# A change to a kernel

A Trainium2 kernel in raw Bass. Each change is traced through the code before it is run; then its result is given, and at the end why.

## The inputs

From the reference program:

~~~python
D_MODEL = 1024
BATCH = 1
SEQ = 256
DEPTH = 2
DEC_BATCH = 8
DEC_SEQ = 8
PAST_LEN = 2048
PAGE_SIZE = 128
GM_WIDTH = 1024
GM_GROUPS = 4
GM_GROUP_DIM = GM_WIDTH // GM_GROUPS
GM_CHUNK = 128
HG_HEADS = 8
HG_DK = 128
HG_DV = 128
HG_WIDTH = HG_HEADS * HG_DK
HG_CHUNK = 64
D_FF = 2816
N_EXPERTS = 8
TOP_K = 2
D_FF_EXPERT = 2816
N_DENSE = (DEPTH + 1) // 2
N_MOE = DEPTH // 2
IN_COLS = 2 * GM_WIDTH + 4 * HG_WIDTH + 2 * D_MODEL
EPS = 1e-6
kernel_name = "hybrid_gmlp_hgrn2_decoder_step"
_drawn_inputs = setup_inputs
def setup_inputs(seed: int = 0) -> dict:
    key = jax.random.key(seed)
    ks = jax.random.split(key, 40)
    nrm = lambda k, shape, s: jax.random.normal(k, shape, jnp.float32) * s
    d = D_MODEL
    return {
        "x_prompt": nrm(ks[0], (BATCH, SEQ, d), 1.0),
        "x_sample": nrm(ks[1], (DEC_BATCH, DEC_SEQ, d), 1.0),
        "c_prompt": nrm(ks[2], (BATCH, d), 1.0),
        "c_sample": nrm(ks[3], (DEC_BATCH, d), 1.0),
        "state_hgrn": nrm(ks[4], (DEPTH, DEC_BATCH, HG_HEADS, HG_DK, HG_DV), 0.5),
        "w_in": nrm(ks[5], (DEPTH, d, IN_COLS), d ** -0.5),
        "gm_ln_w": 1.0 + nrm(ks[6], (DEPTH, GM_WIDTH), 0.02),
        "gm_ln_b": nrm(ks[7], (DEPTH, GM_WIDTH), 0.02),
        "gm_ws": nrm(ks[8], (DEPTH, GM_GROUPS, GM_CHUNK, GM_CHUNK), GM_CHUNK ** -0.5),
        "gm_bs": 1.0 + nrm(ks[9], (DEPTH, GM_GROUPS, GM_CHUNK), 0.02),
        "hg_lb_raw": nrm(ks[10], (DEPTH, HG_WIDTH), 0.5),
        "hg_norm_w": 1.0 + nrm(ks[11], (DEPTH, HG_DV), 0.02),
        "w_branch_a": nrm(ks[12], (DEPTH, GM_WIDTH, d), GM_WIDTH ** -0.5),
        "w_branch_b": nrm(ks[13], (DEPTH, HG_WIDTH, d), HG_WIDTH ** -0.5),
        "w_out": nrm(ks[14], (DEPTH, d, d), d ** -0.5),
        "w_ada": nrm(ks[15], (DEPTH, d, 6 * d), 0.5 * d ** -0.5),
        "b_ada": nrm(ks[16], (DEPTH, 6 * d), 0.02),
        "norm_pre_mix": 1.0 + nrm(ks[17], (DEPTH, d), 0.02),
        "norm_post_mix": 1.0 + nrm(ks[18], (DEPTH, d), 0.02),
        "norm_pre_ffn": 1.0 + nrm(ks[19], (DEPTH, d), 0.02),
        "norm_post_ffn": 1.0 + nrm(ks[20], (DEPTH, d), 0.02),
        "w_ffn_gate": nrm(ks[21], (N_DENSE, d, D_FF), d ** -0.5),
        "w_ffn_up": nrm(ks[22], (N_DENSE, d, D_FF), d ** -0.5),
        "w_ffn_down": nrm(ks[23], (N_DENSE, D_FF, d), D_FF ** -0.5),
        "w_router": nrm(ks[24], (N_MOE, d, N_EXPERTS), d ** -0.5),
        "b_router": nrm(ks[25], (N_MOE, N_EXPERTS), 0.01),
        "w_exp_gate": nrm(ks[26], (N_MOE, N_EXPERTS, d, D_FF_EXPERT), d ** -0.5),
        "w_exp_up": nrm(ks[27], (N_MOE, N_EXPERTS, d, D_FF_EXPERT), d ** -0.5),
        "w_exp_down": nrm(ks[28], (N_MOE, N_EXPERTS, D_FF_EXPERT, d), D_FF_EXPERT ** -0.5),
    }
def setup_inputs(seed=0):
    import zlib
    import numpy as np
    out = dict(_drawn_inputs(seed))
    spreads = {}
    factors = {'gm_ln_w': 7.736,
     'gm_ln_b': 8.885,
     'gm_bs': 10.394,
     'hg_norm_w': 3.793,
     'norm_post_mix': 2.731,
     'norm_post_ffn': 3.095,
     'b_router': 2.852}
    for name, (base, spread) in spreads.items():
        noise = np.random.default_rng([zlib.crc32(name.encode()), seed]).standard_normal(out[name].shape)
        drawn = base * np.exp(spread * noise) if base else spread * noise
        out[name] = __import__('jax').numpy.asarray(drawn.astype(out[name].dtype))
    for name, factor in factors.items():
        out[name] = (out[name] * factor).astype(out[name].dtype)
    return out
~~~

## The kernel

This version passes the check below. Parts that the changes do not touch are left out, as marked.

~~~python
from contextlib import ExitStack
import numpy as np
import concourse.bass as bass
from concourse import mybir
F32 = mybir.dt.float32
F32R = mybir.dt.float32r
I32 = mybir.dt.int32
U8 = mybir.dt.uint8
U32 = mybir.dt.uint32
ALU = mybir.AluOpType
ACT = mybir.ActivationFunctionType
AX = mybir.AxisListType
P = 128
D = 1024
KD = D // P
TP = 256
NS, LS = 8, 8
TS = NS * LS
T = TP + TS
SEQS = 1 + NS
TT = 3
# ... lines 22 to 30 left out
ADA_TILES = 6 * KD
EXTRA = 4
JOBS = NE + EXTRA
GROUPS = [(0, 512), (1024, 512), (2048, 384)]
GPAIRS = KD * len(GROUPS)
PAIRS = GPAIRS + KF // 2
HI_RING, RAW_RING = 5, 7
TQ = T // 4
AHEAD = 2
def side_units():
    units = {p: [] for p in range(PAIRS)}
    for d in range(KD):
        units[d + 2].append(("combine", d))
    for t, p in enumerate((10, 11, 18, 19, 26, 27)):
        units[p].append(("turn", t))
    units[13].append(("place", 0))
    units[16].append(("pick", 0))
    plan, number = {}, 0
    for p in range(PAIRS):
        plan[p] = [(number + i, what, k) for i, (what, k) in enumerate(units[p])]
        number += len(units[p])
    return plan, number
SIDE, JAUX = side_units()
assert JAUX % 2 == 0
FILLS = {28: 0, 30: 1}
HM_TILES = (2, 0, 1)
HM_BANKS = ((4, 5, 6), (2, 1, 4))
TABLE_PAIRS = {17: 0, 20: 1, 22: 2, 25: 3, 28: 4}
# ... lines 59 to 65 stand in the diff
def tile_at(t):
    c0, w = GROUPS[t // 2]
    return (c0 + w * (t % 2)) // P, w // P
TURNED = {tile_at(k)[0]: s for units in SIDE.values() for s, what, k in units if what == "turn"}
PARTS = ["f", "q", "v", "i", "u", "g", "A", "ga", "gb", "B", "O"]
COL = {"u": 0, "v": 1024, "q": 2048, "f": 3072, "i": 4096, "g": 5120, "ga": 6144, "gb": 7168}
RIDES = {("ga", 0): [(0, "o", 0), (9, "norm", 0)],
         ("ga", 1): [(0, "o", 1), (4, "within", 0), (9, "norm", 1)],
         ("ga", 2): [(0, "o", 2), (8, "read", 0), (9, "norm", 2), (11, "back", 0), (13, "step", 0), (15, "step", 1)],
         ("ga", 3): [(0, "o", 3), (8, "read", 1), (11, "back", 1), (13, "step", 2), (15, "step", 3), (15, "norm", 3)],
         ("gb", 0): [(0, "read", 2), (2, "read", 3), (8, "back", 2), (9, "back", 3),
                     (10, "step", 4), (12, "step", 5), (14, "step", 6), (15, "step", 7)],
         ("gb", 1): [(0, "read", 4), (2, "read", 5), (8, "back", 4), (9, "back", 5),
                     (10, "step", 8), (12, "step", 9), (14, "step", 10), (15, "step", 11)],
         ("gb", 2): [(0, "read", 6), (2, "read", 7), (8, "back", 6), (9, "back", 7), (10, "spread", 0), (11, "spread", 1),
                     (12, "step", 12), (13, "spread", 2), (14, "step", 13), (15, "spread", 3)],
         ("gb", 3): [(2, "norm", 4), (8, "spread", 4)]}
BY_M = [(m, k) for ks in (range(4), range(4, 8)) for m in range(2) for k in ks]
BY_K = [(m, k) for k in range(8) for m in range(2)]
ENDS_LAST = [(m, k) for ks in (range(4), range(4, 6), range(6, 8)) for m in range(2) for k in ks]
LASTS = {"o": 4, "within": 4, "read": 1, "back": 1, "step": 1, "norm": 1, "spread": 1}
BASE = {}
GU_BASE, DOWN_BASE = 44, 66
for _l in range(DEPTH):
    for _n, _p in enumerate(PARTS):
        BASE[_l, _p] = _l * 70 + 4 * _n
CHUNKS = 70 + 44
SH1, SC1, G1, SH2, SC2, G2 = range(6)
ADA_GROUPS = [(0, SC1), (0, SH1), (0, G1), (0, SH2), (0, SC2), (0, G2),
# ... lines 95 to 101 left out
def weight_units():
# ... lines 103 to 105 left out
    left = [(g, k) for g in range(FIRST_GROUPS, len(ADA_GROUPS)) if g not in PAUSE_GROUPS for k in range(0, KD, 2)]
# ... lines 107 to 125 left out
def mod_tile(l, kind):
    return ADA_GROUPS.index((l, kind)) % ADA_SLOTS * KD
def made_group(l, kind):
    return ADA_GROUPS.index((l, kind)) + 1
# ... lines 130 to 166 left out
def build(nc, a, out):
    ctx = ExitStack()
    with ctx:
        sems = {}
        def sem(name):
            if name not in sems:
                sems[name] = ctx.enter_context(nc.semaphore(name))
            return sems[name]
        low = (nc.sbuf_base + 31) // 32 * 32
        def at(name, shape, dt, offset):
            return nc.alloc_sbuf_tensor_at(name, shape, dt, offset=low + offset, align_bytes=16)
        RING = 0
        O_X = 73728
        O_H1 = O_X + 10240
        HLB = 4 * (KD * T + 64)
        O_H2 = O_H1 + 2 * HLB
# ... lines 183 to 185 left out
        O_I = O_K + 10240
# ... lines 187 to 201 left out
        H1H = at("h1h", [P, KD * T + 64], F32R, O_H1)
        H1L = at("h1l", [P, KD * T + 64], F32R, O_H1 + HLB)
# ... lines 204 to 226 left out
        PAUSE_O = [[O_I, O_I + 4096, O_I + 8192, O_V, O_F, O_F + 4096, O_F + 8192, O_V + 4096],
                   [O_H1, O_H1 + 4096, O_H1 + HLB, O_H1 + HLB + 4096, O_H2, O_H2 + 4096, O_H2 + HLB, O_H2 + HLB + 4096]]
# ... lines 229 to 233 left out
        PRH = at("prh", [P, KF, T], F32R, O_F)
        PRL = at("prl", [P, KF, T], F32R, O_F + 4 * KF * T)
        XTM = at("xtm", [P, TT, D], F32, O_I)
        CT = at("ct", [SEQS, D], F32, O_Q)
        VR = at("vr", [P, 2, P], F32, O_K)
        HMF = at("hmf", [P, TT, D], F32, O_H1)
        XG = at("xg", [P, D], F32, O_H1 + 12288)
        XEH = at("xeh", [P, KD, P], F32R, O_H1 + 24576)
        XEL = at("xel", [P, KD, P], F32R, O_H1 + 28672)
        HT2 = at("ht2", [P, KD, T], F32, O_I)
        GTH = at("gth", [P, KF, P], F32R, O_I)
        GTL = at("gtl", [P, KF, P], F32R, O_I + 11264)
        PM = at("pm", [P, TT, P], F32R, O_I + 22528)
        O_R = RING + 8 * D * RAW_RING
        WR = at("wr", [P, KD, NE], F32, O_R)
        BR = at("br", [P, NE], F32, O_R + 256)
        WC = at("wc", [P, TT, 2], F32, O_R + 2320)
        IW = at("iw", [P, 2], F32, O_R + 2352)
        IDX = at("idx", [P, 1], U32, O_R + 2368)
        SW = at("sw", [P, 1], F32, O_R + 304)
        SG = at("sg", [P, 2, 512], F32, O_R + 2560)
        YEL = at("yel", [P, D], F32R, O_R + 6656)
        YEH = at("yeh", [P, D], F32R, O_R + 10752)
        PTS = at("pts", [P, T], F32R, O_R + 14848)
        SPARE = at("spare", [P, 1], F32, O_R + 2304)
        R0 = O_R + 320
        LG = at("lg", [P, TT, NE], F32, R0)
        ZS = at("zs", [P, 2, TT], F32, R0)
# ... lines 262 to 268 stand in the diff
        S1 = at("s1", [P, TT, NE], F32, R0 + 320)
        S2 = at("s2", [P, TT, NE], F32, R0 + 416)
        SEL = at("sel", [P, TT, NE], F32, R0 + 512)
        WT = at("wt", [P, TT, NE], F32, R0 + 608)
        PR = at("pr", [P, TT, 4], F32, R0 + 704)
        POS = at("pos", [P, TT, NE], F32, R0 + 768)
        CNT = at("cnt", [P, 8, NE], F32, R0 + 864)
        POSJ = at("posj", [P, TT, JOBS + 1], F32, R0 + 1184)
        WJ = at("wj", [P, TT, JOBS + 1], F32, R0 + 1376)
        OH = at("oh", [P, 3, EXTRA, NE], F32, O_H1 + 16384)
        JT = at("jt", [P, EXTRA, TT, NE], F32, O_H1 + 16768)
        PRE = at("pre", [P, 3, 16], F32, O_H1 + 17152)
        JR = at("jr", [P, EXTRA, TT], F32, O_H1 + 17344)
        XI = at("xi", [1, 8], I32, R0 + 1824)
        XF = at("xf", [P, 8], F32, R0 + 1856)
        o = O_M
        CF = at("cf", [P, C_N], F32, o)
        CSF = at("csf", [P, KD, SEQS], F32, o + 7952)
        ROOT1 = at("root1", [P, 1], F32, o + 8288)
        EPST = at("epst", [P, 1], F32, o + 8304)
        MARK = at("mark", [P, 35], F32, o + 18656)
        CM = at("cm", [P, 8, P], U8, o + 2112)
        ONESR = at("ones", [P, P], F32R, o + 3136)
        ONES = ONESR[:, :].bitcast(F32)
        MOD = at("mod", [P, ADA_SLOTS * KD, SEQS], F32, o + 3648)
        ROWS = at("rows", [P, CW], F32, o + 5952)
        VEC = at("vec", [P, 2, P], F32, o + 7104)
        RST = at("rst", [P, 512], F32, o + 8416)
        KM = at("km", [P, HEADS, P], F32, o + 8416)
        WSTR = at("wstr", [P, G4, P], F32, o + 16096)
        RSTD = at("rstd", [P, 512], F32, o + 10464)
        AM = at("am", [P, KD, SEQS], F32, o + 12512)
        LB = at("lb", [P, DEPTH, KD], F32, o + 12800)
        OML = at("oml", [P, DEPTH, KD], F32, o + 12864)
        LT = at("lt", [P, 3, KD], F32, o + 12928)
        BP = at("bp", [P, HEADS, 2], F32, o + 13024)
        BS = at("bs", [P, HEADS, NS], F32, o + 13088)
        BN = at("bn", [P, TT, 12], F32, o + 13344)
# ... lines 307 to 312 stand in the diff
        assert low + o + 19300 <= nc.sbuf_usable_end, (low + o + 18656, nc.sbuf_usable_end)
        HD = nc.dram_tensor("h_rows", [T + 1, D], F32).ap()
        PS = ctx.enter_context(nc.psum_tensor("ps", [P, 8, 512], F32))
        ident = CF[:, C_ID:C_ID + P]
        wide = {}
        for l in range(DEPTH):
            for p in PARTS:
                src = {"A": a["w_branch_a"], "B": a["w_branch_b"], "O": a["w_out"]}.get(p, a["w_in"])
                wide[l, p] = (src[l].rearrange("(k p) n -> p k n", p=P), COL.get(p, 0))
        ada_src = [a["w_ada"][l].rearrange("(k p) n -> p k n", p=P) for l in range(DEPTH)]
        gate_src = a["w_ffn_gate"][0].rearrange("(k p) n -> p k n", p=P)
        up_src = a["w_ffn_up"][0].rearrange("(k p) n -> p k n", p=P)
        down_src = a["w_ffn_down"][0].rearrange("(k p) n -> p k n", p=P)
        raw_in = [sem(f"raw_in{n}") for n in range(RAW_UNITS)]
        first_in = [sem(f"first_in{n}") for n in range(KD)]
        hi_made, lo_made = sem("hi_made"), sem("lo_made")
        unit_used = sem("unit_used")
        psum_out = sem("psum_out")
        ada_made, rows_out, turned = sem("ada_made"), sem("rows_out"), sem("turned")
        aux_in, aux_out = sem("aux_in"), sem("aux_out")
        sq_made, sq_used, ms_made, std_made = sem("sq_made"), sem("sq_used"), sem("ms_made"), sem("std_made")
        dve_step = sem("dve_step")
        x_ready = sem("x_ready")
        operand = sem("operand")
        m_raw = [sem(f"m_raw{n}") for n in range(RAW_RING)]
        m_hi, m_lo, m_used = sem("m_hi"), sem("m_lo"), sem("m_used")
        gate_out, prod_made, y_made = sem("gate_out"), sem("prod_made"), sem("y_made")
        m_aux_in, m_aux_out, p_made, gt_hi = sem("m_aux_in"), sem("m_aux_out"), sem("p_made"), sem("gt_hi")
        m_tile, xe_in, xe_out, y_hi = sem("m_tile"), sem("xe_in"), sem("xe_out"), sem("y_hi")
        xe_hi, idx_made, xg_in, hd_stored = sem("xe_hi"), sem("idx_made"), sem("xg_in"), sem("hd_stored")
# ... lines 343 to 347 left out
        def hm_unit(i, h):
            t = HM_TILES[i]
            n = P if t < 2 else TS
            return HMF[0:n, t, 512 * h:512 * h + 512], PS[0:n, HM_BANKS[h][i], :]
# ... lines 352 to 362 left out
        def _(sp):
            def load_pause(s, n):
                l, kind = ADA_GROUPS[PAUSE_GROUPS[s]]
                sp.dma_start(PAUSE[s % 2][n][:, :].unsqueeze(1), ada_src[l][:, n:n + 1, kind * D:(kind + 1) * D])\
                    .then_inc(sem(f"pause_in{n // 4}"), 16)
            def load_unit(n):
                kind, what = UNITS[n]
                if kind == "ada":
                    g, k = what
                    l, part = ADA_GROUPS[g]
# ... lines 373 to 406 left out
            def load_job(job, e, first=False):
# ... lines 408 to 410 left out
                for n in range(PAIRS):
# ... lines 412 to 422 left out
                    if first and n == RAW_RING - 1:
                        for i, t in enumerate(HM_TILES):
                            rows = P if t < 2 else TS
                            sp.wait_ge(sem("hm0_out"), i + 1)
                            sp.wait_ge(sem("hm1_out"), i + 1)
                            sp.dma_start(HD[1 + P * t:1 + P * t + rows, :], HMF[0:rows, t, :]).then_inc(hd_stored, 16)
# ... lines 429 to 450 left out
        def _(dve):
# ... lines 452 to 462 left out
            def modulation(g, bank=7):
                see.next(turned)
                l, kind = ADA_GROUPS[g]
# ... lines 466 to 472 left out
                ins.then_inc(ada_made, 1)
# ... lines 474 to 509 left out
            def pre_norm_dve(l, w, shift, scale, parts, with_stats=True, lows=None):
# ... lines 511 to 513 left out
                dve.wait_ge(ada_made, max(made_group(l, shift), made_group(l, scale)))
# ... lines 515 to 553 left out
            def gate_dve(l, w, kind):
                g = mod_tile(l, kind)
                dve.wait_ge(ada_made, made_group(l, kind))
# ... lines 557 to 608 left out
            dve.wait_ge(ada_made, 1)
# ... lines 610 to 620 left out
            dve.wait_ge(ada_made, 2)
# ... lines 622 to 970 left out
            def choose(job):
                for t in range(TT):
                    V.tensor_scalar(PM[:, t, :], CF[:, C_IOTA:C_IOTA + P], POSJ[:, t, bass.ds(job, 1)], None,
# ... lines 974 to 978 left out
            def low_fill(k, number):
                dve.wait_ge(xe_hi, number + 1)
                V.tensor_tensor(XEL[:, 4 * k:4 * k + 4, :], PS[:, FILL_BANKS[k], :].rearrange("p (k n) -> p k n", k=4),
                                XEH[:, 4 * k:4 * k + 4, :].bitcast(F32), ALU.subtract).then_inc(xe_out, 1)
            for i in range(TT):
                dve.wait_ge(sem("hm_in"), i + 1)
                V.tensor_copy(*hm_unit(i, 0)).then_inc(sem("hm0_out"), 1)
# ... lines 986 to 1000 left out
            V.tensor_tensor(S1[:, :, :], io, TOPF[:, :, 0:1].broadcast_to([P, TT, NE]), ALU.is_equal)
            st(V.tensor_tensor(S2[:, :, :], io, TOPF[:, :, 1:2].broadcast_to([P, TT, NE]), ALU.is_equal))
            st(V.tensor_tensor(SEL[:, :, :], S1[:, :, :], S2[:, :, :], ALU.add))
            see.step(V.memset(SEL[TS:P, 2, :], 0.0), sem("sel_made"))
            st(V.tensor_tensor(XG[:, 0:P], ident, CF[:, C_IOTA:C_IOTA + P], ALU.mult))
            st(V.tensor_reduce(IW[:, 1:2], XG[:, 0:P], AX.X, ALU.add))
            for t in range(TT):
                ins = V.tensor_scalar(WC[:, t, 1:2], IW[:, 1:2], float(1 + P * t), None, ALU.add)
            st(ins)
            see.next(sem("top_exp"))
            st(V.tensor_scalar(PR[:, :, 1:2], PR[:, :, 0:1], 1.0, None, ALU.add))
            st(V.reciprocal(PR[:, :, 2:3], PR[:, :, 1:2]))
            st(V.tensor_tensor(PR[:, :, 3:4], PR[:, :, 0:1], PR[:, :, 2:3], ALU.mult))
            V.tensor_tensor(S1[:, :, :], S1[:, :, :], PR[:, :, 2:3].broadcast_to([P, TT, NE]), ALU.mult)
            st(V.tensor_tensor(S2[:, :, :], S2[:, :, :], PR[:, :, 3:4].broadcast_to([P, TT, NE]), ALU.mult))
            st(V.tensor_tensor(WT[:, :, :], S1[:, :, :], S2[:, :, :], ALU.add))
            see.next(sem("pos_in"))
            posv = PS[:, 1, 0:32].rearrange("p (t e) -> p t e", e=8)
            V.tensor_copy(CNT[:, 0, :], posv[:, 3, :])
            st(V.tensor_scalar(POS[:, :, :], posv[:, 0:TT, :], 1e6, None, ALU.add))
            st(V.tensor_tensor(POS[:, :, :], POS[:, :, :], SEL[:, :, :], ALU.mult))
            st(V.tensor_scalar(POS[:, :, :], POS[:, :, :], -1e6, None, ALU.add))
            V.tensor_copy(POSJ[:, :, 0:NE], POS[:, :, :])
            V.tensor_copy(WJ[:, :, 0:NE], WT[:, :, :])
            V.memset(POSJ[:, :, JOBS:], -1.0)
            st(V.memset(WJ[:, :, JOBS:], 0.0))
            choose(0)
            dve.wait_ge(sem("pick_in"), 1)
# ... lines 1029 to 1035 stand in the diff
            for k in range(2):
                low_fill(k, k)
            dve.wait_ge(m_aux_out, 2)
            V.memset(SW[:, :], 0.0).then_inc(y_made, 1)
            def tables(part):
                if part < 4:
                    (first_table, owners, extra_slots, extra_weights)[part]()
                else:
                    st(V.tensor_copy(XF[:, 4:5], CNT[:, 5, NE - 1:NE]))
                    V.tensor_copy(XI[0:1, 0:5], XF[0:1, 0:5]).then_inc(sem("routed"), 1)
                    see.next(sem("routed"))
            def first_table():
                V.memset(PRE[:, :, :], 0.0)
                V.tensor_scalar(CNT[:, 1, :], CNT[:, 0, :], float(P), None, ALU.is_gt)
                st(V.tensor_scalar(CNT[:, 2, :], CNT[:, 0, :], float(2 * P), None, ALU.is_gt))
                V.tensor_tensor(CNT[:, 3, :], CNT[:, 1, :], CNT[:, 2, :], ALU.add)
                st(V.tensor_tensor(PRE[:, 0, 9:16], CNT[:, 1, 0:7], CNT[:, 2, 0:7], ALU.add))
                st(V.tensor_tensor(PRE[:, 1, 8:16], PRE[:, 0, 8:16], PRE[:, 0, 7:15], ALU.add))
                st(V.tensor_tensor(PRE[:, 2, 8:16], PRE[:, 1, 8:16], PRE[:, 1, 6:14], ALU.add))
                st(V.tensor_tensor(CNT[:, 4, :], PRE[:, 2, 8:16], PRE[:, 2, 4:12], ALU.add))
                st(V.tensor_tensor(CNT[:, 5, :], CNT[:, 4, :], CNT[:, 3, :], ALU.add))
            def owners():
                n = [P, EXTRA, NE]
                first, end = CNT[:, 4:5, :].broadcast_to(n), CNT[:, 5:6, :].broadcast_to(n)
                ks = CF[:, C_IOTA8:C_IOTA8 + EXTRA].unsqueeze(2).broadcast_to(n)
                V.tensor_tensor(OH[:, 0], first, ks, ALU.is_le)
                st(V.tensor_tensor(OH[:, 1], end, ks, ALU.is_gt))
                st(V.tensor_tensor(OH[:, 0], OH[:, 0], OH[:, 1], ALU.mult))
# ... lines 1064 to 1081 left out
            def job_dve(job, first=False):
                m_lo_part(job, 2)
                m_lo_part(job, 3)
                for p in range(PAIRS):
# ... lines 1086 to 1100 left out
                                                         YEH[:, 512 * h:512 * h + 512].bitcast(F32),
                                                         ALU.mult, ALU.subtract)
                        ins.then_inc(y_made, 1)
                    if p < PAIRS - 2:
                        m_lo_part(job, p + HI_RING - 1)
                    if p == 0:
                        dve.wait_ge(sem("iw_made"), 1)
                        dve.wait_ge(y_made, job + 1)
                        V.tensor_copy(SW[:, :], IW[:, 0:1])
                    if p - 1 in FILLS:
                        low_fill(FILLS[p - 1], job * 2 + (2 + FILLS[p - 1]))
                    for s, what, k in SIDE[p]:
                        bank = 4 + s % 2
                        if what == "combine":
                            dve.wait_ge(m_aux_in, job * JAUX + (s + 1))
                            V.tensor_tensor(SA[:, k, :], SA[:, k, :], PS[:, bank, 0:T], ALU.add)\
                                .then_inc(m_aux_out, 1)
                        elif what == "turn":
                            f0, nf = tile_at(k)
                            dve.wait_ge(gt_hi, job * 6 + (k + 1))
                            V.tensor_tensor(GTL[:, f0:f0 + nf, :],
                                            PS[:, bank, 0:nf * P].rearrange("p (k n) -> p k n", k=nf),
                                            GTH[:, f0:f0 + nf, :].bitcast(F32), ALU.subtract)\
                                .then_inc(m_aux_out, 1)
                        elif what == "place":
                            dve.wait_ge(m_aux_in, job * JAUX + (s + 1))
                            V.tensor_copy(PTS[:, :], PS[:, bank, 0:T]).then_inc(m_aux_out, 1)
                        else:
                            dve.wait_ge(m_aux_in, job * JAUX + (s + 1))
                            V.tensor_copy(IW[:, :], PS[:, bank, 0:2]).then_inc(m_aux_out, 1)
                            dve.wait_ge(m_aux_out, job * JAUX + (AHEAD + s + 1))
                            V.tensor_copy(IDX[:, :], IW[:, 1:2]).then_inc(idx_made, 1)
                    if p == 14:
                        choose(job + 1)
                    if first and p in TABLE_PAIRS:
                        tables(TABLE_PAIRS[p])
            job_dve(0, first=True)
            with dve.Fori(1, NE) as job:
                job_dve(job)
            dve.wait_ge(sem("routed"), 1)
            extra = dve.value_load(XI[0:1, 4:5], min_val=0, max_val=EXTRA)
            with dve.Fori(0, EXTRA) as k:
                with dve.If(k < extra):
                    job_dve(k + NE)
            dve.wait_ge(m_aux_out, extra * JAUX + (NE * JAUX + AHEAD))
            dve.wait_ge(xe_out, extra * 2 + (NE * 2 + 2))
            V.tensor_copy(SPARE[:, 0:1], SW[:, :]).then_inc(idx_made, EXTRA)
            see.step(V.memset(ZS[:, :, :], 0.0), sem("zs_zero"))
            dve.wait_ge(sem("gt_out"), 4)
            for i, (t, h) in enumerate(LAST_TILES):
                n, g = (P, 0) if t < 2 else (TS, 1)
                dve.wait_ge(sem("z_squared"), i + 1)
                V.tensor_tensor(XTM[0:n, t, 512 * h:512 * h + 512], PS[0:n, Z_BANKS[t][h], :],
                                GT[0:n, g, 512 * h:512 * h + 512], ALU.mult).then_inc(sem("z_gated"), 1)
            see.step(V.tensor_tensor(ZT[:, :], ZS[:, 0, :], ZS[:, 1, :], ALU.add), sem("z_summed"))
            see.next(sem("z_root"))
            st(V.reciprocal(ZT[:, :], ZT[:, :]))
            dve.wait_ge(sem("z_gated"), len(LAST_TILES))
            for t, h in LAST_TILES:
                n = P if t < 2 else TS
                see.next(sem("xt_in"))
                V.scalar_tensor_tensor(XTM[0:n, t, 512 * h:512 * h + 512], XTM[0:n, t, 512 * h:512 * h + 512],
# ... lines 1163 to 1165 left out
        def _(act):
# ... lines 1167 to 1404 left out
                                act.wait_ge(sem("ffn_prod"), i)
                            A.activation(T1[:, j], banks(j), (ACT.Silu, ACT.Copy)[j]).then_inc(psum_out, 1)
                            hi_next(c)
                        act.wait_ge(sem("ffn_prod"), i + 1)
                        A.activation(PRH[:, 2 * i:2 * i + 2, :], T2[:, :, :], ACT.Copy).then_inc(sem("ffn_hi"), 1)
                    for k in range(4):
                        c = DOWN_BASE + k
                        for part in range(6):
                            hi_until(BEFORE[PLACE[c, part]] + HI_UNITS)
                        out_chunk(c, k)
                    square_x(2)
            states_stored(act, 1)
            def m_hi_part(job, n):
                w = 4 * GROUPS[n % PAIRS // KD][1] if n % PAIRS < GPAIRS else 2 * D
                act.wait_ge(m_raw[n % RAW_RING], job * (32 * (PAIRS // RAW_RING)) + 32 * (n // RAW_RING + 1))
                if n >= HI_RING:
                    act.wait_ge(m_used, job * PAIRS + (n - HI_RING + 1))
                A.activation(MHI[:, n % HI_RING, 0:w], MRAW[:, n % RAW_RING, 0:w], ACT.Copy).then_inc(m_hi, 1)
            def gathered(k, number):
                act.wait_ge(xe_in, number + 1)
                A.activation(XEH[:, 4 * k:4 * k + 4, :],
                             PS[:, FILL_BANKS[k], :].rearrange("p (k n) -> p k n", k=4), ACT.Copy).then_inc(xe_hi, 1)
            for i in range(TT):
                act.wait_ge(sem("hm_in"), TT + i + 1)
                A.activation(*hm_unit(i, 1), ACT.Copy).then_inc(sem("hm1_out"), 1)
            pause_rows(2)
            see.next(sem("top_made"))
# ... lines 1432 to 1437 stand in the diff
                for h in range(2):
# ... lines 1439 to 1446 stand in the diff
                A.activation(SPARE[:, 0:1], ONES[:, 0:1], ACT.Silu)
                for p in range(PAIRS):
                    if p < GPAIRS and p % KD == KD - 1:
                        w = GROUPS[p // KD][1]
                        for i in range(2):
                            act.wait_ge(m_tile, job * 9 + (3 * (p // KD) + 1 + 2 * i))
                            A.activation(SG[:, i, 0:w], PS[:, GROUP_BANKS[p // KD][2 * i], 0:w],
                                         ACT.Silu).then_inc(gate_out, 1)
                    if p == PAIRS - 1:
                        act.wait_ge(m_used, job * PAIRS + PAIRS)
                        for h in range(2):
                            A.activation(YEH[:, 512 * h:512 * h + 512], PS[:, DOWN_BANKS[h], :], ACT.Copy,
                                         scale=SW[:, 0:1]).then_inc(y_hi, 1)
                    if p < PAIRS - 2:
                        m_hi_part(job, p + HI_RING)
                    for s, what, k in SIDE[p]:
                        if what == "turn":
                            f0, nf = tile_at(k)
                            act.wait_ge(m_aux_in, job * JAUX + (s + 1))
                            A.activation(GTH[:, f0:f0 + nf, :],
                                         PS[:, 4 + s % 2, 0:nf * P].rearrange("p (k n) -> p k n", k=nf), ACT.Copy)\
                                .then_inc(gt_hi, 1)
                    if p in FILLS:
                        gathered(FILLS[p], job * 2 + (2 + FILLS[p]))
            with act.Fori(0, NE) as job:
                job_act(job)
            act.wait_ge(sem("routed"), 1)
# ... lines 1474 to 1487 left out
        def _(pool):
# ... lines 1489 to 1503 left out
            pool.wait_ge(ada_made, FIRST_GROUPS)
# ... lines 1505 to 1579 left out
            pool.wait_ge(hd_stored, 16 * TT)
            for job in range(NE + EXTRA + 1):
                if job > NE:
                    pool.wait_ge(xg_in, 16 * job)
                pool.wait_ge(idx_made, job + 1)
                pool.indirect_dma_start(XG[:, :], None, HD, bass.IndirectOffsetOnAxis(IDX[:, 0:1], 0)).then_inc(xg_in, 16)
            pool.wait_ge(xg_in, 16 * (NE + EXTRA + 1))
# ... lines 1587 to 1589 left out
        def _(pe):
# ... lines 1591 to 1598 left out
            def stat(first, last):
# ... lines 1600 to 1605 left out
                for c in range(4):
                    ins = M.matmul(PS[32 * c:32 * c + 32, 6, 0:TQ], ONES[:, 0:32],
                                   square_slot(counts["sq"] - 1)[:, c * TQ:(c + 1) * TQ], start=first, stop=last,
                                   skip_group_check=True)
                ins.then_inc(sq_used, 1)
            def spread_rstd(bank):
                counts["spread"] += 1
                pe.wait_ge(sem("recip_made"), counts["spread"])
                for c in range(4):
                    ins = M.matmul(PS[:, bank, c * TQ:(c + 1) * TQ],
                                   CF[:, C_ID + 32 * c:C_ID + 32 * c + 1].broadcast_to([P, P]), RSTD[:, 0:TQ],
                                   start=True, stop=True, skip_group_check=True)
                ins.then_inc(sem("rstd_spread"), 1)
            def stat_heads(l, n):
# ... lines 1620 to 1626 left out
                for c in range(4):
                    ins = M.matmul(PS[32 * c:32 * c + 32, 6, 0:P], mark_, OSQ[:, c * P:(c + 1) * P], start=(n % 4 == 0),
                                   stop=(n >= 3), skip_group_check=True)
                ins.then_inc(sq_used, 1)
            def warm(n, bank):
                for _ in range(n):
                    M.matmul(PS[:, bank, 0:T], ONES[:, :], CF[:, 0:T], start=True, stop=True)
# ... lines 1634 to 1636 left out
            def rows(src, k, bank):
                for c in range(4):
                    ins = M.matmul(PS[32 * c:32 * c + SEQS, bank, 0:CW], CSF[:, k, :], src[:, c * CW:(c + 1) * CW],
                                   start=(k == 0), stop=(k == KD - 1), skip_group_check=True)
# ... lines 1641 to 1653 left out
            def modulation(c, part):
                if (c, part) in TURN_AT:
                    turn(TURN_AT[c, part], ROWS, 7)
                if (c, part) in ROWS_AT:
                    g, k, u = ROWS_AT[c, part]
                    if k == 0:
                        pe.wait_ge(ada_made, g)
                    for n in range(2):
                        rows_unit(u + n, k + n, 7)
            def high_products(out_, w, v, start):
                M.matmul(out_, w, v[0], start=start, stop=False, skip_group_check=True)
                M.matmul(out_, w, v[1], start=False, stop=False, skip_group_check=True)
# ... lines 1666 to 1673 left out
            def pause(s, half):
                pe.wait_ge(ada_made, PAUSE_GROUPS[s])
# ... lines 1676 to 1681 left out
            def channels(parts, l, need=None, order=BY_M, side=None, middle=None, end=None):
                def one(c, j, n):
                    for part in range(2):
# ... lines 1685 to 1697 left out
                        for m, k in order[8 * part:8 * part + 8]:
                            s = slice(k % 4 * CW + m * P, k % 4 * CW + (m + 1) * P)
                            ins = M.matmul(PS[:, 2 * j + m, 0:T], w[1][:, s], parts[0][:, k * T:(k + 1) * T],
                                           start=False, stop=(k == KD - 1), skip_group_check=True)
# ... lines 1702 to 1706 left out
            def tokens(parts, l):
                def one(c, j, n):
# ... lines 1709 to 1712 left out
                    for part in range(2):
                        w = unit(c, part)
                        for t in range(2):
                            for k in range(4 * part, 4 * part + 4):
                                s = slice(k % 4 * CW, (k % 4 + 1) * CW)
                                q = slice(k * T + t * P, k * T + (t + 1) * P)
                                for x_ in parts:
                                    M.matmul(place(t), x_[:, q], w[0][:, s], start=(k == 0 and t != 1 and x_ is parts[0]),
                                             stop=False, skip_group_check=True)
                        for k in range(4 * part, 4 * part + 4):
                            M.matmul(place(2), both(k), w[0][:, k % 4 * CW:(k % 4 + 1) * CW], start=(k == 0), stop=False,
                                     skip_group_check=True)
                        lo_ready(c, part)
                        for t in range(TT):
                            for k in range(4 * part, 4 * part + 4):
                                x_ = parts[0][:, k * T + t * P:k * T + (t + 1) * P] if t < 2 else both(k)
                                ins = M.matmul(place(t), x_, w[1][:, k % 4 * CW:(k % 4 + 1) * CW],
                                               start=False, stop=(k == KD - 1), skip_group_check=True)
# ... lines 1731 to 1775 left out
            warm(3, 0)
            n_operand = 0
            read_at = {}
            for l in range(DEPTH):
# ... lines 1780 to 1844 left out
                for k in range(4):
# ... lines 1846 to 1853 left out
                    for m in range(2):
# ... lines 1855 to 1857 left out
                        M.matmul(o_[:, 0:T], ONESR[32 * g:32 * g + 2, :], BGSR[32 * g:32 * g + 2, :], start=True, stop=False,
                                 skip_group_check=True)
                        M.matmul(o_[:, 0:P], VT[:, 0, s], WST[:, g, :], start=False, stop=False, skip_group_check=True)
                        M.matmul(o_[:, P:TP], VT[:, 1, s], WSTR[:, g, :], start=False, stop=False, skip_group_check=True)
                        ins = M.matmul(o_[:, TP:T], VT[0:TS, 2, s], WSS[:, g, :], start=False, stop=True,
                                       skip_group_check=True)
# ... lines 1864 to 1983 left out
                warm(2, 0)
# ... lines 1985 to 1988 left out
                if l == 0:
                    warm(3, 0)
                if l == 0:
# ... lines 1992 to 1998 left out
                    for k in range(4):
                        c = DOWN_BASE + k
                        for part in range(6):
# ... lines 2002 to 2013 left out
                            for kf in kfs:
                                for m in range(2):
                                    s = slice(kf % 4 * CW + m * P, kf % 4 * CW + (m + 1) * P)
                                    ins = M.matmul(PS[:, 2 * (k % 2) + m, 0:T], w[1][:, s], PRH[:, kf, :],
                                                   start=False, stop=(kf == KF - 1), skip_group_check=True)
# ... lines 2019 to 2025 left out
                    warm(2, 0)
# ... lines 2027 to 2030 left out
                    warm(3, 0)
            def hm(i, h):
# ... lines 2033 to 2038 left out
            warm(4, 2)
            pe.wait_ge(aux_out, x[0])
            pe.wait_ge(sem("wr_in"), 32)
            for d in range(KD):
                pe.wait_ge(sem("hs_made"), mark["hs"] - 1 + d // 4)
                pe.wait_ge(sem("hp_made"), d + 1)
                for t in range(TT):
                    n = P if t < 2 else TS
                    ins = M.matmul(PS[0:n, 0, 8 * t:8 * t + 8], HT2[:, d, t * P:t * P + n], WR[:, d, :],
                                   start=(d == 0 and t == 0), stop=(d == KD - 1), skip_group_check=True)
                if d == 3:
                    for i in range(TT):
                        hm(i, 0)
            ins.then_inc(sem("lg_in"), 1)
            for i in range(TT):
                if i == 2:
                    pe.wait_ge(sem("hm0_out"), 1)
                hm(i, 1)
            pe.wait_ge(sem("hm1_out"), 2)
            warm(1, 3)
            pe.wait_ge(sem("sel_made"), 1)
            M.matmul(PS[:, 1, 0:24], CF[:, C_TRI:C_TRI + P], SEL[:, :, :], start=True, stop=False, skip_group_check=True)
            for e in range(TT):
                ins = M.matmul(PS[:, 1, 8 * e + 8:32].rearrange("p (t e) -> p t e", e=NE), ONES[:, :],
                               SEL[:, e:e + 1, :].broadcast_to([P, TT - e, NE]), start=False, stop=(e == TT - 1),
                               skip_group_check=True)
            ins.then_inc(sem("pos_in"), 1)
            pause_turn(2)
            warm(2, 3)
            def fill(k):
                for d in range(4):
                    s = slice((4 * k + d) * P, (4 * k + d + 1) * P)
                    ins = M.transpose(PS[:, FILL_BANKS[k], d * P:(d + 1) * P], XG[:, s], ident)
                ins.then_inc(xe_in, 1)
            def pick(out_):
                for t in range(TT):
                    ins = M.matmul(out_, PM[:, t, :].bitcast(F32), WC[:, t, :], start=(t == 0), stop=(t == TT - 1))
                return ins
            def combine(d, bank):
                o_, s = PS[:, bank, 0:T], slice(d * P, (d + 1) * P)
                M.matmul(o_, YEH[:, s], PTS[:, :], start=True, stop=False)
# ... lines 2080 to 2101 stand in the diff
                    return MHI[:, p % HI_RING, :], MLO[:, p % RAW_RING, :]
                def lo_ready(p):
                    pe.wait_ge(m_lo, job * PAIRS + (p + 1))
                def gate_up(p, halves):
                    g, k, w = p // KD, p % KD, GROUPS[p // KD][1]
                    hi_, lo_ = pair(p)
                    for i in halves:
                        for j in range(2):
                            s = slice((2 * j + i) * w, (2 * j + i + 1) * w)
                            o_ = PS[:, GROUP_BANKS[g][2 * i + j], 0:w]
                            M.matmul(o_, XEH[:, k, :], hi_[:, s], start=(k == 0), stop=False)
                            M.matmul(o_, XEL[:, k, :], hi_[:, s], start=False, stop=False)
                    lo_ready(p)
                    for i in halves:
                        for j in range(2):
                            s = slice((2 * j + i) * w, (2 * j + i + 1) * w)
                            ins = M.matmul(PS[:, GROUP_BANKS[g][2 * i + j], 0:w], XEH[:, k, :], lo_[:, s],
                                           start=False, stop=(k == KD - 1))
                            if k == KD - 1 and 2 * i + j < 3:
                                ins.then_inc(m_tile, 1)
                    return ins
                for p in range(PAIRS):
                    pe.wait_ge(m_hi, job * PAIRS + (p + 1))
                    hi_, lo_ = pair(p)
                    ins = None
                    if p < GPAIRS and p % KD == 0:
# ... lines 2128 to 2133 stand in the diff
                            pe.wait_ge(y_made, job + 1)
                        gate_up(p - 1, (1,)).then_inc(m_used, 1)
                        ins = gate_up(p, (1,))
                    elif p < GPAIRS:
                        ins = gate_up(p, (0, 1))
                    else:
                        kfs = range(2 * (p - GPAIRS), 2 * (p - GPAIRS) + 2)
                        for kf in kfs:
                            if kf == 0:
                                pe.wait_ge(prod_made, job * 6 + 4)
                            if kf in TURNED:
                                pe.wait_ge(m_aux_out, job * JAUX + (AHEAD + 1 + TURNED[kf]))
                            for h in range(2):
                                s = slice((2 * (kf % 2) + h) * 512, (2 * (kf % 2) + h + 1) * 512)
                                M.matmul(PS[:, DOWN_BANKS[h], :], GTH[:, kf, :], hi_[:, s], start=(kf == 0), stop=False)
                                M.matmul(PS[:, DOWN_BANKS[h], :], GTL[:, kf, :], hi_[:, s], start=False, stop=False)
                        lo_ready(p)
                        for kf in kfs:
                            for h in range(2):
                                s = slice((2 * (kf % 2) + h) * 512, (2 * (kf % 2) + h + 1) * 512)
                                ins = M.matmul(PS[:, DOWN_BANKS[h], :], GTH[:, kf, :], lo_[:, s],
                                               start=False, stop=(kf == KF - 1))
                    if ins is not None:
                        ins.then_inc(m_used, 1)
                    for s, what, k in SIDE[p]:
                        bank = 4 + s % 2
                        pe.wait_ge(m_aux_out, job * JAUX + (AHEAD + s - 1))
                        if what == "combine":
# ... lines 2162 to 2167 left out
                        elif what == "place":
                            for t in range(TT):
                                ins = M.transpose(PS[:, bank, t * P:(t + 1) * P], PM[:, t, :].bitcast(F32), ident)
# ... lines 2171 to 2174 left out
                    if p in FILLS:
                        if FILLS[p] == 0:
                            pe.wait_ge(xg_in, job * 16 + 32)
                            pe.wait_ge(prod_made, job * 6 + 6)
                        fill(FILLS[p])
# ... lines 2180 to 2188 left out
            for t, h in LAST_TILES:
                n, t0 = (P if t < 2 else TS), P * t
                for d in range(4):
                    M.matmul(PS[0:n, Z_BANKS[t][h], d * P:(d + 1) * P], SA[:, 4 * h + d, t0:t0 + n], ident,
                             start=(d == 0), stop=False, is_transpose=True, skip_group_check=True)
            pe.wait_ge(y_made, extra + (NE + 1))
            for t, h in LAST_TILES:
                n, t0, s = (P if t < 2 else TS), P * t, slice(512 * h, 512 * h + 512)
                M.matmul(PS[0:n, Z_BANKS[t][h], :], PTS[:, t0:t0 + n], YEH[:, s], start=False, stop=False,
                         skip_group_check=True)
                M.matmul(PS[0:n, Z_BANKS[t][h], :], PTS[:, t0:t0 + n], YEL[:, s], start=False, stop=True,
                         skip_group_check=True).then_inc(sem("z_in"), 1)
# ... lines 2201 to 2231 left out
~~~

## The check

Each version is built for the chip and then run in the instruction-level simulator with its race detector on. The run must end, and the outputs must be finite and agree with the reference within bounds. A version can fail by a data race, a semaphore race, a deadlock, NaN or inf, wrong values, a read of memory that it has not written, or a refusal by the build. The simulator fills memory that was never written with NaN and refuses most reads of bytes that still belong to an earlier tile.

## Change 1, to the kernel above

~~~diff
--- before.py
+++ after.py
@@ -59,7 +59,7 @@
 GROUP_BANKS = [(0, 1, 2, 3), (6, 7, 2, 3), (0, 1, 6, 7)]
 DOWN_BANKS = (2, 3)
 FILL_BANKS = (6, 7)
-GT_BANKS = ((2, 3), (5, 1))
+GT_BANKS = ((2, 3), (4, 5))
 Z_BANKS = ((0, 1), (4, 5), (6, 7))
 XT_BANKS = ((2, 3), (0, 1), (4, 5))
 LAST_TILES = [(t, h) for t in range(3) for h in range(2)]
@@ -262,7 +262,6 @@
         ZT = at("zt", [P, TT], F32, R0 + 32)
         GT = at("gt", [P, 2, D], F32, O_H1)
         ZQ = at("zq", [P, 6, 512], F32, RING + 24 * D)
-        GE = at("ge", [P, KD, TS], F32, O_H1 + 8192)
         TOPV = at("topv", [P, TT, 8], F32, R0 + 96)
         TOPI = at("topi", [P, TT, 8], U32, R0 + 192)
         TOPF = at("topf", [P, TT, 2], F32, R0 + 288)
@@ -307,6 +306,7 @@
         MV = at("mv", [P, TT, 4], F32, o + 13488)
         T1 = at("t1", [P, 2, 2, T], F32, o + 13536)
         RD = at("rd", [P, 2, 2 * P], F32, o + 16096)
+        GE = at("ge", [P, KD, TS], F32, o + 13536)
         BGS = at("bgs", [P, T], F32, O_A + 7680)
         BGSR = at("bgsr", [P, T], F32R, O_A + 8960)
         SECOND = at("second", [P, 1], F32, o + 19296)
@@ -1029,7 +1029,6 @@
             picked(PS[:, 0, 0:2])
             pause_turned(2)
             gate_dve(1, 48, G2)
-            dve.wait_ge(hd_stored, 16 * TT)
             V.tensor_copy(GE[:, :, :].rearrange("p k (s t) -> p k s t", s=NS), seq(AM)).then_inc(sem("ge_made"), 1)
             m_lo_part(0, 0)
             m_lo_part(0, 1)
@@ -1432,6 +1431,8 @@
             A.activation(PR[:, :, 0:1], PR[:, :, 0:1], ACT.Exp).then_inc(sem("top_exp"), 1)
             for n in range(3):
                 m_hi_part(0, n)
+            for k in range(2):
+                gathered(k, k)
             act.wait_ge(hd_stored, 16 * TT)
             act.wait_ge(sem("gt_in"), 1)
             for g in range(2):
@@ -1439,8 +1440,6 @@
                     n = (P, TS)[g]
                     A.activation(GT[0:n, g, 512 * h:512 * h + 512], PS[0:n, GT_BANKS[g][h], :], ACT.Copy)\
                         .then_inc(sem("gt_out"), 1)
-            for k in range(2):
-                gathered(k, k)
             def job_act(job):
                 m_hi_part(job, 3)
                 m_hi_part(job, 4)
@@ -2080,22 +2079,26 @@
                 return M.matmul(o_, YEL[:, s], PTS[:, :], start=False, stop=True)
             pe.wait_ge(p_made, 1)
             pick(PS[:, 0, 0:2]).then_inc(sem("pick_in"), 1)
+            for i in range(2):
+                pe.wait_ge(sem(f"hm{i}_out"), TT)
+            for k in range(2):
+                if k:
+                    pe.wait_ge(ada_made, len(ADA_GROUPS))
+                for d in range(4 * k, 4 * k + 4):
+                    for t in range(TT):
+                        n = P if t < 2 else TS
+                        ins = M.matmul(PS[:, FILL_BANKS[k], d % 4 * P:(d % 4 + 1) * P], HMF[0:n, t, d * P:(d + 1) * P],
+                                       PM[0:n, t, :].bitcast(F32), start=(t == 0), stop=(t == TT - 1),
+                                       skip_group_check=True)
+                ins.then_inc(xe_in, 1)
             pe.wait_ge(sem("gate_made"), 4)
             pe.wait_ge(sem("ge_made"), 1)
-            pe.wait_ge(sem("hm0_out"), TT)
             for g in range(2):
                 for d in range(KD):
                     gate = GE[:, d, :] if g else AM[:, d, 0:1].broadcast_to([P, P])
                     ins = M.matmul(PS[0:(P, TS)[g], GT_BANKS[g][d // 4], d % 4 * P:(d % 4 + 1) * P], gate, ident,
                                    start=True, stop=True, skip_group_check=True)
             ins.then_inc(sem("gt_in"), 1)
-            warm(3, 4)
-            pe.wait_ge(xg_in, 16)
-            for k in range(2):
-                if k:
-                    pe.wait_ge(ada_made, len(ADA_GROUPS))
-                fill(k)
-            pe.wait_ge(sem("gt_out"), 4)
             def job_pe(job):
                 pe.wait_ge(xe_out, job * 2 + 2)
                 def pair(p):
@@ -2128,6 +2131,8 @@
                         gate_up(p, (0,))
                     elif p < GPAIRS and p % KD == 1:
                         gate_up(p, (0,))
+                        if p == 1:
+                            pe.wait_ge(sem("gt_out"), 4)
                         if p > KD:
                             pe.wait_ge(prod_made, job * 6 + (0, 2, 3)[p // KD])
                         else:
~~~

### Trace

1. The diff, hunk by hunk.
- `GT_BANKS` g=1 moves from banks (5,1) to (4,5).
- `GE` moves from O_H1+8192 (inside HMF) to o+13536 (on T1), 2048 bytes.
- DVE drops `dve.wait_ge(hd_stored, 16 * TT)` before the GE write.
- ACT moves `gathered(0)` and `gathered(1)` ahead of the GT copies.
- PE builds the first expert's operand by matmul from HMF and PM into banks 6 and 7, with the hm0_out wait moved ahead of it and a new wait on hm1_out. It drops `warm(3, 4)`, `pe.wait_ge(xg_in, 16)` and the two `fill(k)` calls, and moves the gt_out wait.
- `job_pe` gains a gt_out wait at p == 1.

2. GT banks. Bank 4 held hm unit (0,0), read by DVE, and (2,1), read by ACT. Bank 5 held (1,0). PE now waits for `hm{i}_out` at 3 for both halves before the new matmuls, so all those reads are complete. Inside job 0, `SIDE` first uses bank 4 at p=2 (s=0). ACT's reads of banks 2 to 5 are closed by gt_out ≥ 4 at p=1, before that. Banks 2 and 3 are first written by `gate_up(0, (1,))`, which follows the new wait. At p=0 and p=1 the half (0,) writes only banks 0 and 1. Bank 0 was read by DVE in `picked`, before `ge_made`, which PE waits for. Bank 1 was read through `posv` earlier in DVE's order. No bank is left open here.

3. GE on T1. T1 is 2·2·320·4 = 5120 bytes, o+13536 to o+18656, where MARK begins. GE ends at o+15584, below RD and WSTR at o+16096, so the buffer fits. T1's printed writer is ACT in the dense FFN, whose products are long consumed by then. Its uses in omitted lines cannot be seen. PE reads GE after ge_made. Since GE no longer lies on HMF, the removed hd_stored wait is not needed for it.

4. GT over HMF. GT occupies O_H1 to O_H1+8192, and HMF O_H1 to O_H1+12288. Does ACT overwrite HMF while PE or the HD stores read it? ACT now passes `gathered(1, 1)`, which needs xe_in ≥ 2, set by the last new matmul at completion. Then it waits for hd_stored 48. The Trainium skill says matmuls complete in program order, so every HMF read is over. This is covered.

5. Operands and values of the new matmuls. The stationary operand is `HMF[0:n, t, d*P:(d+1)*P]`, [n,128] fp32. The moving one is `PM[0:n, t, :]` viewed as F32, [n,128]. The output is [128,128] in columns d%4·128 of bank 6 or 7. It computes the sum over tokens of HMF[token, d]·PM[token, slot], which is the transposed gathered row. For t=2, n=64, so no unwritten rows are read. An empty slot gives zeros; the former path took an HD row whose writer is not printed. Each column group of three (t=0,1,2) finishes before the next `start`, so clearing the bank's written bits does no harm. Bank 7 is used by the modulation; the k=1 group waits for `ada_made` at its full count. Bank 6 needs hm0_out 3, which is waited for.

6. XEH and XEL at O_H1+24576 and O_H1+28672 do not touch HMF or XG (O_H1+12288 to 16384). ACT writes XEH after xe_in, thus after PE's older reads of that region. DVE's `low_fill` waits for xe_hi. The counts remain xe_in 2, xe_hi 2 and xe_out 2, which match `job * 2 + 2` for job 0.

7. Can the new order stall? ACT waits for xe_in 1, which needs p_made and the hm counts, all earlier. xe_in 2 needs the last ada_made from DVE's `pause_turned(2)`, which needs the turn PE issued earlier and ACT's `pause_rows(2)`, also earlier. DVE reaches GE without needing ACT's GT. No cycle appears.

8. The removed wait on xg_in. Pool is unchanged: `for job in range(NE + EXTRA + 1)` waits `idx_made` ≥ job+1 and gathers through IDX into XG, and waits for xg_in only when `job > NE`. So gather 0 is still issued, though nobody reads its rows. Previously PE waited for xg_in ≥ 16 before `fill`, and everything in job 0 hung from that through xe_in, xe_hi and m_used. Who now waits for gather 0 before the next writer of IDX or XG?

9. The next writer of IDX is DVE in job 0, p=16, `V.tensor_copy(IDX[:, :], IW[:, 1:2]).then_inc(idx_made, 1)`. Its waits are m_aux_in (from PE) and m_aux_out (DVE's own). PE's path to there is p_made, hm0_out/hm1_out, ada_made, gate_made, ge_made, gt_out, xe_out, m_hi and m_lo. None follows from xg_in or from anything Pool does after its gather. gt_out does follow hd_stored, but that orders the stores of HD, not the gather that reads them. So gather 0's read of IDX and this DVE write have no order in the printed code.

10. The next writer of XG is gather 1, issued once idx_made ≥ 2. Pool does not wait for xg_in ≥ 16 (job=1 is not > NE). Gather 0 and gather 1 both write all 4096 bytes per partition of XG. Does the shared Pool queue order them? The Trainium skill's DMA page states that two DMAs through the same engine or queue are not ordered, and that only the completion semaphore is. The first printed xg_in wait by PE is now `job * 16 + 32` = 32 at p=28 of job 0, after both gathers. It demands both completions but does not put one before the other, so late gather-0 bytes could also be the ones left in XG.

11. A middle job for comparison: in job 1, PE at p=28 of job 0 already waited for xg_in 32, so gather 1 was complete before the IDX write at job 1, p=16, and before gather 2. For job 8, PE's wait in job 7−1=6 and then job 7 does the same. For job > NE the explicit wait serves. Only the pair 0/1 lost its link. In time, gather 0 would normally end long before p=16, so wrong numbers are unlikely, and a detector that judges by ordering is what meets this.

12. Weighing. The counts, banks, operands and GT/HMF overlay hold up. The fault is the orphaned gather 0: its read of IDX against DVE's write at job 0, p=16, then its write of XG against gather 1. An omitted wait elsewhere, or a detector that treats the Pool queue as ordered and the index read as settled at issue, could hide it. The forecast is a data race on IDX or XG, present on every schedule as a missing order.

Verdict before the run: it fails with a data race (chance of passing: 30 in 100).

### Result

The version failed with a data race.

~~~text
RaceCondition: Single-core race (core 0)
WRITE(idx_123) without proper synchronization with prior op READ(idx_123) that updates xg_in to 16, but this WRITE only waited on xg_in >= 0.
Prior Instruction I-6749 :  PL DMACopy out=[dt.float32@xg_112_set:[[1024, 128], [1, 1024]]] in=[dt.float32@h_rows_set:[[1024, 321], [1, 1024]], dt.uint32@idx_123_set:[[1, 128], [1, 1]], R[Pool_last_index_6747]] queue=qPoolDynamic mode=Copy oob_is_err=True cce_op=AluOpType.bypass single_packet=False ant_dge_precooked=False  update:S[xg_in]+=16
Current Instruction I-3658 : DVE TensorCopy wait:S[m_aux_out]>=14 out=[dt.uint32@idx_123_set:[[1, 128], [1, 1]]] in=[dt.float32@iw_122_set+1:[[2, 128], [1, 1]]]  update:S[idx_made]++1
~~~

## Trying a fix

Step 9 names this fault. I-6749 is gather 0; I-3658 is job 0's `IDX` copy at p=16, whose `m_aux_out` wait is 2 + 11 + 1 = 14. A DVE wait for `xg_in` 16 before it also closes step 10's pair through `idx_made`.

~~~diff
--- before.py
+++ after.py
@@ -1129,4 +1129,6 @@
                             V.tensor_copy(IW[:, :], PS[:, bank, 0:2]).then_inc(m_aux_out, 1)
                             dve.wait_ge(m_aux_out, job * JAUX + (AHEAD + s + 1))
+                            if first:
+                                dve.wait_ge(xg_in, 16)
                             V.tensor_copy(IDX[:, :], IW[:, 1:2]).then_inc(idx_made, 1)
                     if p == 14:
~~~

Gather 0 now completes before job 0 rewrites `IDX`, and gather 1 waits for that write through `idx_made`, so its increment follows the new wait. Later jobs keep PE's wait at p=28. Gather 0 needs only `hd_stored` 48 and `idx_made` 1, both independent of this point, so no stall is expected. No tile moves. The remaining risk is a later fault that the stop at p=16 hid, such as wrong values from the new matmuls. Chance of passing: 88 in 100.

The patched version passed the check.

The run confirms that one wait in job 0 is enough for the check; later jobs keep PE's wait at p=28, and nothing was run on a chip. The patch cures the fault. It gives up only DVE's freedom to pass the pick of job 0 before gather 0 ends. "Gather 0 needs only `hd_stored` 48 and `idx_made` 1" is too narrow: the Pool stream also waits for `ada_made` at `FIRST_GROUPS`, and its left-out lines are unseen.

## Why change 1 failed

The rule is the Trainium skill's (DMA: Bandwidth & Descriptors): a DMA is known to be over once its full completion increment has arrived. After the change DVE's write of `IDX` followed neither that increment of gather 0 nor anything else that waits for the gather. Before the change, PE's wait on xg_in led through `fill`, xe_in, xe_hi, xe_out and the pair loop to m_aux_in for the pick.

On a chip that order is missing too. The first gather has sixteen weight pairs of time to finish, so corruption is unlikely but nothing excludes it; not run.

The trace in hindsight. The forecast before the run was right, by the real cause; steps 8 and 9 decided it. Step 11 reaches a true conclusion by partly wrong reasons. Before the IDX write of job 8 it is PE's wait in job 7, for 7·16+32 = 144, that covers gather 8; the wait in job 6 reaches only 128. Past NE, Pool's own xg_in wait orders the gathers into XG, but not DVE's writes of IDX, which PE's p=28 waits still order. Step 9's list of PE waits is short: prod_made, y_made and m_aux_out also come before p=16, yet the printed DVE increments of y_made and m_aux_out do not follow from a gather. Steps 3 and 7 rested partly on left-out lines about T1 and the pause turns; the patched version passes with one wait added, which settles them for the check. The XG pair of step 10 was not reported; the added wait removes it too. Step 12's doubt, that the checker might treat the index read as settled at issue, is refuted.

To carry over. When a consumer's wait on a gather is removed but the gather is still issued, look for every later write of its index tile, source or destination and every later read of its destination, and check that each still follows the gather's completion semaphore.
